# A change to a kernel

A Trainium2 kernel in Tile. Each change is traced through the code before it is run; then its result is given, and at the end why.

## The inputs

From the reference program:

~~~python
D_MODEL = 1024
BATCH = 1
SEQ = 1024
DEPTH = 2
N_EVEN = (DEPTH + 1) // 2
N_ODD = DEPTH // 2
CHUNK = 64
EPS = 1e-6
RET_HEADS = 4
RET_DV = D_MODEL // 2 // RET_HEADS
RET_DK = RET_DV
ROPE_BASE = 10000.0
GLA_HEADS = 4
GLA_DV = D_MODEL // 2 // GLA_HEADS
GLA_DK = GLA_DV // 2
GLA_RANK = 16
GLA_TAU = 16.0
AB_SIZES = (RET_HEADS * RET_DK, RET_HEADS * RET_DK, RET_HEADS * RET_DV, RET_HEADS * RET_DV,
            GLA_HEADS * GLA_DK, GLA_HEADS * GLA_DK, GLA_HEADS * GLA_DV, GLA_HEADS * GLA_DV,
            GLA_RANK)
AB_IN = sum(AB_SIZES)
HGRN_DK = 128
HGRN_HEADS = D_MODEL // HGRN_DK
HGRN_DV = D_MODEL // HGRN_HEADS
C_IN = 4 * D_MODEL
D_FF = ((8 * D_MODEL // 3 + 255) // 256) * 256
N_EXPERTS = 8
TOP_K = 2
EXPERT_FF = 7 * D_MODEL // 2
OUT_SCALE = (2 * DEPTH) ** -0.5
kernel_name = "hybrid_retnet_gla_hgrn2_moe_trunk"
_drawn_inputs = setup_inputs
def setup_inputs(seed: int = 0) -> dict:
    key = jax.random.key(seed)
    ks = jax.random.split(key, 24)
    f32 = jnp.float32
    def nrm(k, shape, scale):
        return jax.random.normal(k, shape, f32) * scale
    def gain(k, shape):
        return 1.0 + 0.02 * jax.random.normal(k, shape, f32)
    ds = D_MODEL ** -0.5
    return {
        "x": nrm(ks[0], (BATCH, SEQ, D_MODEL), 1.0),
        "positions": jnp.broadcast_to(jnp.arange(SEQ, dtype=jnp.int32), (BATCH, SEQ)),
        "norm_mix_g": gain(ks[1], (DEPTH, D_MODEL)),
        "norm_ffn_g": gain(ks[2], (DEPTH, D_MODEL)),
        "final_norm_g": gain(ks[3], (D_MODEL,)),
        "ab_w_in": nrm(ks[4], (N_EVEN, D_MODEL, AB_IN), ds),
        "gla_w_a2": nrm(ks[5], (N_EVEN, GLA_RANK, GLA_HEADS * GLA_DK), GLA_RANK ** -0.5),
        "gla_b_a2": nrm(ks[6], (N_EVEN, GLA_HEADS * GLA_DK), 0.1),
        "ret_norm_g": gain(ks[7], (N_EVEN, RET_DV)),
        "gla_norm_g": gain(ks[8], (N_EVEN, GLA_DV)),
        "ab_w_out": nrm(ks[9], (N_EVEN, D_MODEL, D_MODEL), ds * OUT_SCALE),
        "ffn_w_gate": nrm(ks[10], (N_EVEN, D_MODEL, D_FF), ds),
        "ffn_w_up": nrm(ks[11], (N_EVEN, D_MODEL, D_FF), ds),
        "ffn_w_down": nrm(ks[12], (N_EVEN, D_FF, D_MODEL), D_FF ** -0.5 * OUT_SCALE),
        "hgrn_lb_logits": nrm(ks[13], (DEPTH, HGRN_HEADS * HGRN_DK), 0.1),
        "c_w_in": nrm(ks[14], (N_ODD, D_MODEL, C_IN), ds),
        "hgrn_norm_g": gain(ks[15], (N_ODD, HGRN_DV)),
        "c_w_out": nrm(ks[16], (N_ODD, D_MODEL, D_MODEL), ds * OUT_SCALE),
        "moe_router": nrm(ks[17], (N_ODD, D_MODEL, N_EXPERTS), ds),
        "moe_w_gate": nrm(ks[18], (N_ODD, N_EXPERTS, D_MODEL, EXPERT_FF), ds),
        "moe_w_up": nrm(ks[19], (N_ODD, N_EXPERTS, D_MODEL, EXPERT_FF), ds),
        "moe_w_down": nrm(ks[20], (N_ODD, N_EXPERTS, EXPERT_FF, D_MODEL), EXPERT_FF ** -0.5 * OUT_SCALE),
    }
def setup_inputs(seed=0):
    import zlib
    import numpy as np
    out = dict(_drawn_inputs(seed))
    spreads = {}
    factors = {'norm_mix_g': 2.733,
     'final_norm_g': 8.992,
     'gla_b_a2': 3.401,
     'ret_norm_g': 22.076,
     'gla_norm_g': 22.535,
     'hgrn_lb_logits': 6.533,
     'hgrn_norm_g': 26.876,
     'norm_ffn_g': 8.0}
    for name, (base, spread) in spreads.items():
        noise = np.random.default_rng([zlib.crc32(name.encode()), seed]).standard_normal(out[name].shape)
        drawn = base * np.exp(spread * noise) if base else spread * noise
        out[name] = __import__('jax').numpy.asarray(drawn.astype(out[name].dtype))
    for name, factor in factors.items():
        out[name] = (out[name] * factor).astype(out[name].dtype)
    return out
~~~

## The kernel

This version passes the check below. Parts that the changes do not touch are left out, as marked.

~~~python
import math
from contextlib import ExitStack, contextmanager
import numpy as np
import concourse.bass as bass
import concourse.tile as tile
from concourse import mybir
from concourse.masks import make_identity
F32 = mybir.dt.float32
F32R = mybir.dt.float32r
I32 = mybir.dt.int32
U32 = mybir.dt.uint32
U8 = mybir.dt.uint8
AF = mybir.ActivationFunctionType
OP = mybir.AluOpType
PSUM = bass.MemoryType.PSUM
T = 1024
D = 1024
HT = 512
P = 128
KB = D // P
D_FF = 2816
E_FF = 3584
N_EXP = 8
CAP = 288
TR = 96
CAPS = (256, 288, 284, 280, 272, 264, 256, 256)
BASE = [sum(CAPS[:r]) for r in range(N_EXP + 1)]
N_MAIN = BASE[N_EXP]
MAX_MORE = 3
N_X = 7
N_ROWS = N_MAIN + N_X * CAP
I_MORE = N_EXP * CAP
I_SPARE = I_MORE + N_X * CAP
N_IDX = -(-(I_SPARE + 2 * T) // P) * P
TILES_SEEN = 6
EPS = 1e-6
LEVELS = (1, 2, 4, 8, 16, 32, 64)
BUFS = {"s": 2, "row": 2, "vg": 4, "xr": 3, "hn": 4, "mxl": 2}
C_DEC, C_QDEC, C_KDEC, C_INV, C_BEF, C_MASK = 0, 512, 1024, 1028, 1029, 1157
N_MASK = P + 64 * 7
def shape_constants():
# ... lines 42 to 51 left out
    qdec = np.tile(np.exp((j[None, :] + 1.0) * lg[:, None]).reshape(1, -1), (P, 1))
# ... lines 53 to 55 left out
    f32 = np.concatenate([(dec * sc).reshape(P, -1), qdec, kdec * sc,
                          np.tile(inv, 2)[:, None],
# ... lines 58 to 60 left out
class Trunk:
    def __init__(self, tc, ins, consts, scratch, out):
        self.tc, self.nc = tc, tc.nc
        self.i, self.c, self.s, self.out = ins, consts, scratch, out
        self.n = 0
        self.late = []
        self.hold = ()
    def nm(self, base):
        self.n += 1
        return f"{base}{self.n}"
    def pool(self, name, bufs=1, psum=False, **kw):
        kw |= dict(space=PSUM) if psum else {}
        return self.tc.tile_pool(name=self.nm(name), bufs=bufs, reuse_waits="tile", **kw)
    def t(self, pool, shape, tag, bufs=None, dt=F32):
        return pool.tile(shape, dt, name=self.nm(tag), tag=tag, bufs=bufs or BUFS.get(tag))
    def pj(self, shape):
        return self.t(self.pp, shape, "pj")
    def dn(self, shape):
        return self.t(self.pp, shape, "dn")
    def defer(self, ticks, f, *a):
        self.late.append([ticks, f, a])
    def tick(self):
        for e in self.late:
            e[0] -= 1
        go = [e for e in self.late if e[0] <= 0]
        self.late = [e for e in self.late if e[0] > 0]
        with self.tc.issue_after(self.last_mm.ins):
            for _, f, a in go:
                f(*a)
    def flush(self):
        while self.late:
            self.tick()
    def bcast_rows(self, ap, n, parts=P):
        return bass.AP(tensor=ap.tensor, offset=ap.offset, ap=[[0, parts], [1, n]])
    def unit(self, src, pool=None):
        nc = self.nc
        if pool is None:
            pool = self.wps[self.wn % len(self.wps)]
            self.wn += 1
        wp, nst, nhl = pool
        shape = [P, src.shape[1], src.shape[2]]
        st = self.t(wp if nst else self.wps[0][0], shape, "wst", nst or self.wps[0][1])
        nc.sync.dma_start(st, src)
        hi, lo = (self.t(wp, shape, t, nhl, F32R) for t in ("whi", "wlo"))
        with ExitStack() as behind:
            for ins in self.hold:
                behind.enter_context(self.tc.issue_after(ins.ins))
            act = nc.scalar.activation(hi, st, AF.Copy)
            dve = nc.vector.tensor_tensor(lo, st, hi.bitcast(F32), op=OP.subtract)
        self.mark = act, dve
        return hi, lo
    def piece(self, w, c0, n=256, rows=4):
        wv = w.rearrange("(k p) c -> p k c", p=P)
        return [self.unit(wv[:, k:k + rows, c0:c0 + n]) for k in range(0, KB, rows)]
    def mm3(self, ps, l, r, start, stop):
        mm = self.nc.tensor.matmul
        mm(ps, l[0], r[0], start=start, stop=False)
        mm(ps, l[0], r[1], start=False, stop=False)
        self.last_mm = mm(ps, l[1], r[0], start=False, stop=stop)
    def fm(self, pc, banks, xs):
        for u in range(2):
            for b in range(2):
                for n, x in enumerate(xs):
                    for k in range(4):
                        w = [a[:, k, b * P:(b + 1) * P] for a in pc[u]]
                        self.mm3(banks[b][n], w, [a[:, 4 * u + k, :] for a in x],
                                 u == 0 and k == 0, u == 1 and k == 3)
    def tm(self, ps, x, t, pc, order=None):
        rows = KB // len(pc)
        order = order or range(KB)
        for k in order:
            s = slice(t * P, (t + 1) * P)
            self.mm3(ps, [a[:, k, s] for a in x], [a[:, k % rows, :] for a in pc[k // rows]],
                     k == order[0], k == order[-1])
    def rstd(self, ss, n, parts=P):
        nc = self.nc
        r = self.t(self.cp, [P, 4], "rstd", 6)[:parts, :n]
        nc.gpsimd.tensor_scalar(r, ss, 1.0, EPS, op0=OP.mult, op1=OP.add)
        self.last_pow = nc.gpsimd.tensor_tensor(r, r, self.mhalf[:parts, :n], op=OP.pow)
        return r
    def norm_rows(self, pool, tag, h, gain, parts=P):
        nc = self.nc
        hn = self.t(pool, [P, D], tag)[:parts]
        ss = self.t(self.cp, [P, 1], "ss1", 4)[:parts]
        nc.scalar.activation(hn, h, AF.Square, scale=1.0 / 32.0, accum_out=ss)
        r = self.rstd(ss, 1, parts)
        nc.vector.scalar_tensor_tensor(hn, h, r, gain[:parts], op0=OP.mult, op1=OP.mult)
        return hn
    def rows_to_fm(self, ptile, rows, dst, t, blocks=((0, 4, 1.0), (4, 4, 1.0))):
        nc = self.nc
        for b, n, gain in blocks:
            ps = ptile([P, 4, P])[:, :n, :]
            for k in range(n):
                nc.tensor.transpose(ps[:, k, :], rows[:, (b + k) * P:(b + k + 1) * P], self.ident)
            hi, lo = (a[:, b:b + n, t * P:(t + 1) * P] for a in dst)
            nc.scalar.activation(hi, ps, AF.Copy, scale=gain)
            nc.vector.scalar_tensor_tensor(lo, ps, gain, hi.bitcast(F32), op0=OP.mult, op1=OP.subtract)
    def half(self):
        return tuple(self.t(self.hnp, [P, KB, HT], t, 2, F32R) for t in ("xhi", "xlo"))
    def gain_rows(self, pool, tag, ap):
        g = self.t(pool, [P, D], tag)
        self.nc.sync.dma_start(g, self.bcast_rows(ap, D))
        return g
    def build(self, upto=9):
        nc, tc = self.nc, self.tc
        with ExitStack() as ctx:
# ... lines 167 to 170 left out
            self.ident = cp.tile([P, P], F32, name="ident")
            make_identity(nc, self.ident)
            self.mhalf = cp.tile([P, 4], F32, name="mhalf")
# ... lines 174 to 193 left out
    def small_loads(self):
        nc, cp, i = self.nc, self.cp, self.i
        self.hgain = cp.tile([P, 3], F32, name="hgain")
        for n, k in enumerate(("ret_norm_g", "gla_norm_g", "hgrn_norm_g")):
            nc.sync.dma_start(self.hgain[:, n:n + 1], i[k].rearrange("o p -> p o"))
        self.lgt = cp.tile([P, 2, 8], F32, name="lgt")
        nc.sync.dma_start(self.lgt, i["hgrn_lb_logits"].rearrange("l (h p) -> p l h", p=P))
    def lower_bound(self):
        nc, cp, lgt = self.nc, self.cp, self.lgt
        m = cp.tile([P, 8], F32, name="lbm")
        nc.vector.tensor_tensor(m, lgt[:, 0], lgt[:, 1], op=OP.max)
        e = cp.tile([P, 2, 8], F32, name="lbe")
# ... lines 206 to 210 left out
        self.lb = cp.tile([P, 8], F32, name="lb")
        nc.vector.tensor_tensor(self.lb, e[:, 1], m, op=OP.mult)
        self.oml = cp.tile([P, 8], F32, name="oml")
        nc.vector.tensor_scalar(self.oml, self.lb, -1.0, 1.0, op0=OP.mult, op1=OP.add)
        self.omls = cp.tile([P, 8], F32, name="omls")
        nc.vector.tensor_scalar(self.omls, self.oml, P ** -0.5, None, op0=OP.mult)
    @contextmanager
    def mix_pool(self, layer):
        with self.pool("att") as self.ap:
            self.layer = layer
            self.mk = self.ap.tile([P, N_MASK], U8, name=f"mk{layer}")
            self.A = [self.ap.tile([P, 8, P], F32, name=f"A{layer}_{n}", tag=f"A{n}") for n in range(2)]
            yield
    def att_consts(self):
        nc = self.nc
        mf = self.t(self.ap, [P, N_MASK], "row", 1 + self.layer)
        nc.sync.dma_start(mf, self.c["f32"][:, C_MASK:])
        nc.gpsimd.tensor_copy(self.mk, mf)
        for a in self.A:
            nc.gpsimd.memset(a, 0.0)
    def qk(self):
        return self.t(self.ap, [P, T], "qk", (4, 5)[self.layer])
    def qq(self):
        return self.t(self.ap, [P, 2, T + T // 2], "qq", 2 - self.layer)
    def proj_fm(self, w, c0, x, evac):
        pc = self.piece(w, c0)
        banks = [[self.pj([P, HT]) for _ in range(2)] for _ in range(2)]
        self.fm(pc, banks, x)
        evac(banks)
    def proj_tm(self, w, c0, x, dst, func, pc=None):
        pc = pc or self.piece(w, c0)
        for t in range(8):
            ps = self.pj([P, 256])
            self.tm(ps, x[t // 4], t % 4, pc)
            self.nc.scalar.activation(dst[t // 4][:, t % 4, :], ps, func)
    def vg(self):
        return [self.t(self.ap, [P, 4, 256], "vg", 4) for _ in range(2)]
    def ck(self, t, c):
        return t[:, c * P:(c + 1) * P]
    def scores_gated(self, units):
        nc = self.nc
        def rows():
            for u in units:
                for Q, p0, p1, a in u["Q"]:
                    yield u, Q, p0, p1, self.A[a]
        def mask(a, n, shape):
            m = self.mk[:, a:a + n]
            return m[:, None, :].to_broadcast([P] + shape) if len(shape) == 2 else \
                m.rearrange("p (b i) -> p b i", i=shape[2])[:, None, :, :].to_broadcast([P] + shape)
        for u in units:
            u["t"], u["o"] = u["f"], 0
        for u, Q, p0, p1, _ in rows():
# ... lines 263 to 268 left out
        for u, Q, _, _, A in rows():
            for hb in range(2):
                ps = self.dn([P, 4, P])
                for c4 in range(4):
                    c = 4 * hb + c4
                    nc.tensor.matmul(ps[:, c4, :], self.ck(u["K"], c), self.ck(Q, c), start=True, stop=True)
                nc.vector.copy_predicated(A[:, 4 * hb:4 * hb + 4, :], mask(0, P, [4, P]), ps)
        for n, s in enumerate(LEVELS):
            nb = 64 // s
            M = P - s if s >= 32 else P
            m0 = P + 64 * n
            if n == 1:
                for u, Q, _, _, A in rows():
                    for hb in range(2):
                        ps = self.dn([P, 4, 2, 32, 2])
                        for c4 in range(4):
                            c = 4 * hb + c4
# ... lines 286 to 294 left out
            elif n:
                for u in units:
                    h = len(u["Q"])
                    for hb in range(h):
                        cs = range(8 // h * hb, 8 // h * (hb + 1))
                        ps = self.dn([P, len(cs), h, nb, s])
                        Qv = u["QQ"][:, :, :T].rearrange("p a (c b t i) -> p a c b t i", c=8, t=2, i=s)
                        for c in cs:
                            nc.tensor.matmul(ps[:M, c - cs[0]], u["K"][:, c * P:c * P + M], Qv[:, :, c, :, 1, :],
                                             start=True, stop=True)
                        for i, (_, _, _, a) in enumerate(u["Q"]):
                            Av = self.A[a].rearrange("p c (b t i) -> p c b t i", t=2, i=s)[:M, cs[0]:cs[-1] + 1, :, 1, :]
                            nc.vector.copy_predicated(Av, mask(m0, 64, [len(cs), nb, s])[:M], ps[:M, :, i])
            for u in units:
                blocks = T // (2 * s)
# ... lines 310 to 318 left out
                nc.vector.tensor_tensor(Kv, Kv, tv[:, :, 1:2].to_broadcast([P, blocks, s]), op=OP.mult)
                nt = u["f"][:, u["o"]:u["o"] + blocks] if n else u["T"]
                u["o"] += blocks if n else 0
                nc.vector.tensor_tensor(nt, tv[:, :, 0], tv[:, :, 1], op=OP.mult)
                u["t"] = nt
    def keys_to_rows(self, src, scale=1.0):
        nc = self.nc
        dst = self.t(self.ap, [P, 8, P], "kt", 1 + self.layer)
        for hb in range(2):
            ps = self.dn([P, 4, P])
            for c in range(4):
                nc.tensor.transpose(ps[:, c, :], self.ck(src, 4 * hb + c), self.ident)
            nc.scalar.activation(dst[:, 4 * hb:4 * hb + 4, :], ps, AF.Copy, scale=scale)
        return dst
    def state(self):
        return self.t(self.ap, [P, 8, P], "s", 2)
    def states(self, KT, V, vc, decay):
        nc = self.nc
        S = self.state()
        for cb in range(2):
            kv = self.dn([P, 4, P])
            for c4 in range(4 - cb):
                c = 4 * cb + c4
                nc.tensor.matmul(kv[:, c4], KT[:, c, :], V[cb][:, c4, vc], start=True, stop=True)
                if c == 0:
                    nc.vector.tensor_copy(S[:, 1, :], kv[:, 0])
                else:
                    nc.vector.scalar_tensor_tensor(S[:, c + 1, :], S[:, c, :], decay(c), kv[:, c4],
                                                   op0=OP.mult, op1=OP.add)
        return S
    def heads_out(self, heads, V, G, sink):
        nc, ap = self.nc, self.ap
        for hb in range(2):
            ost = self.t(ap, [P, 4, 256], "row", 1 + self.layer)
            for a, (A, inter) in enumerate(heads):
                vc = slice(P * a, P * a + P)
                ps = self.dn([P, 4, P])
                ss = self.t(self.cp, [P, 4], "ss4", 4)
                for c4 in range(4):
                    c = 4 * hb + c4
                    it = inter(c) if c else []
                    nc.tensor.matmul(ps[:, c4, :], A[:, c, :], V[hb][:, c4, vc], start=True, stop=not it)
                    for n, (l, r) in enumerate(it):
                        nc.tensor.matmul(ps[:, c4, :], l, r, start=False, stop=n == len(it) - 1)
                for c4 in range(4):
                    nc.scalar.activation(ost[:, c4, vc], ps[:, c4, :], AF.Square, scale=P ** -0.5,
                                         accum_out=ss[:, c4:c4 + 1])
                r = self.rstd(ss, 4)
                for c4 in range(4):
                    nc.vector.scalar_tensor_tensor(ost[:, c4, vc], ps[:, c4, :], r[:, c4:c4 + 1], G[hb][:, c4, vc],
                                                   op0=OP.mult, op1=OP.mult)
            sink(hb, ost)
    def to_dram(self, col):
        od = self.s["o"].rearrange("(t p) d -> p t d", p=P)
        def sink(hb, ost):
            self.nc.gpsimd.dma_start(od[:, 4 * hb:4 * hb + 4, col:col + 256], ost)
        return sink
    def o_halves(self, spans, blocks):
        oT = [self.half(), self.half()]
        for t in range(8):
            o = self.qk()
            for a, b in spans:
                self.nc.sync.dma_start(o[:, a:b], self.s["o"][t * P:(t + 1) * P, a:b])
            self.rows_to_fm(self.dn, o, oT[t // 4], t % 4, blocks)
        return oT
    def to_halves(self, oT, k0, gain):
        nc = self.nc
        def sink(hb, ost):
            for b in range(2):
                ps = self.dn([P, 4, P])
                for t in range(4):
                    nc.tensor.transpose(ps[:, t, :], ost[:, t, b * P:(b + 1) * P], self.ident)
                hi, lo = (a[:, k0 + b, :].rearrange("p (t i) -> p t i", t=4) for a in oT[hb])
                nc.scalar.activation(hi, ps, AF.Copy, scale=gain)
                nc.vector.scalar_tensor_tensor(lo, ps, gain, hi.bitcast(F32), op0=OP.mult, op1=OP.subtract)
        return sink
    def ab_consts(self):
        nc, ap, cp = self.nc, self.ap, self.cp
        cst = ap.tile([P, C_INV + 1], F32, name="rcst")
        nc.sync.dma_start(cst, self.c["f32"][:, :C_INV + 1])
        wa2 = cp.tile([16, 256], F32, name="wa2")
        nc.sync.dma_start(wa2, self.i["gla_w_a2"][0])
        ba2 = cp.tile([P, 2], F32, name="ba2")
        nc.sync.dma_start(ba2, self.i["gla_b_a2"].rearrange("o (b p) -> p (o b)", p=P))
        return cst, wa2, ba2
    def mix_ab(self, x):
        nc, tc, ap = self.nc, self.tc, self.ap
        w = self.i["ab_w_in"][0]
        for t in range(8):
# ... lines 408 to 413 left out
            hn = self.norm_rows(ap, "s", h, g)
            self.rows_to_fm(self.dn, hn, x[t // 4], t % 4)
        G = self.vg()
        bt = ap.tile([P, 8, 16], F32, name="bt")
# ... lines 418 to 431 left out
        for hf in range(2):
            ps = self.dn([P, 4, P])
            for t in range(4):
                nc.tensor.transpose(ps[:16, t, :], bt[:, 4 * hf + t, :], self.ident)
# ... lines 436 to 441 left out
        def ev_q(banks):
            for b in range(2):
                for hf in range(2):
                    for a in range(2):
                        r = slice(64 * a, 64 * a + 64)
                        nc.vector.tensor_copy(qs[b][r, a, hf * HT:(hf + 1) * HT], banks[b][hf][r])
        def ev_k(banks):
            for b in range(2):
                for hf in range(2):
                    nc.scalar.activation(ks[b][:, hf * HT:(hf + 1) * HT], banks[b][hf], AF.Copy, scale=64 ** -0.5)
# ... lines 452 to 454 left out
        with tc.manual_schedule(engines={mybir.EngineType.Activation}):
            for pr in (1, 0):
                fs[pr] = self.qk()
                for hf in range(2):
                    f = fs[pr][:, hf * HT:(hf + 1) * HT]
                    ps = self.dn([P, HT])
                    nc.tensor.matmul(ps, wa2[:, pr * P:(pr + 1) * P], ba[:16, hf * HT:(hf + 1) * HT], start=True, stop=True)
                    z = self.t(ap, [P, HT], "t2" if hf else "tt", 2)
                    nc.scalar.activation(z, ps, AF.Abs, bias=ba2[:, pr:pr + 1])
                    nc.vector.tensor_scalar(f, ps, ba2[:, pr:pr + 1], 0.0, op0=OP.add, op1=OP.min)
# ... lines 465 to 474 left out
        for pr in (1, 0):
            u = dict(QQ=qs[pr], Q=[(qs[pr][:, a], 64 * a, 64 * a + 64, a) for a in range(2)],
                     K=ks[pr], f=fs[pr], T=self.t(ap, [P, HT], "tt", 2))
            self.scores_gated([u])
            V = self.vg()
            self.proj_tm(w, 2560 + 256 * pr, x, V, AF.Copy)
            if pr == 0:
                G = self.vg()
                self.proj_tm(w, 3072, x, G, AF.Silu)
            KT = self.keys_to_rows(ks[pr])
            S = self.state()
            for c in range(7):
                kv = self.dn([P, 2, P])
                nc.tensor.matmul(kv, KT[:, c, :], V[c // 4][:, c % 4, :], start=True, stop=True)
                for a in range(2):
                    r = slice(64 * a, 64 * a + 64)
                    if c == 0:
                        nc.vector.tensor_copy(S[r, 1, :], kv[r, a, :])
                    else:
                        nc.vector.scalar_tensor_tensor(S[r, c + 1, :], S[r, c, :], u["t"][r, c:c + 1], kv[r, a, :],
                                                       op0=OP.mult, op1=OP.add)
# ... lines 496 to 499 left out
        for pr in range(2):
            Q, K = self.qq(), [self.qk() for _ in range(2)]
            Q = [Q[:, a, :T] for a in range(2)]
            for base, dst in ((0, Q), (512, K)):
                def ev(X, dst=dst):
                    for hf in range(2):
                        s = slice(hf * HT, (hf + 1) * HT)
                        for b in range(2):
                            t = self.t(ap, [P, HT], "t2", 2)
                            nc.vector.tensor_tensor(dst[b][:, s], X[b][hf], cos[:, s], op=OP.mult)
                            for a in range(2):
                                i, o = slice(64 * a, 64 * a + 64), slice(64 - 64 * a, 128 - 64 * a)
                                nc.vector.tensor_tensor(t[o], X[b][hf][i], sin[i, s], op=OP.mult)
                            nc.gpsimd.tensor_tensor(dst[b][:, s], dst[b][:, s], t, op=OP.add)
                self.proj_fm(w, base + 256 * pr, x, ev)
            for a in range(2):
                hd = 2 * pr + a
                for hb in range(2):
                    ps = self.dn([P, 4, P])
                    for c4 in range(4):
                        c = 4 * hb + c4
# ... lines 521 to 525 left out
            V, G = self.vg(), self.vg()
            self.proj_tm(w, 1024 + 256 * pr, x, V, AF.Copy)
            heads = []
            for a in range(2):
                hd = 2 * pr + a
                KT = self.keys_to_rows(K[a], kdec[:, hd:hd + 1])
                S = self.states(KT, V, slice(P * a, P * a + P), lambda c, hd=hd: self.c["cdec"][hd])
# ... lines 533 to 540 left out
    def rotary_tables(self, inv):
# ... lines 542 to 565 left out
        for off, dst, r in ((0.0, sin, r), (math.pi / 2, cos, nh)):
# ... lines 567 to 576 left out
            for hf in range(2):
                for a in range(2):
                    src = nl if a and not off else r
                    nc.sync.dma_start(dst[64 * a:64 * a + 64, hf * HT:(hf + 1) * HT], src[64 * hf:64 * hf + 64, :])
        return cos, sin
    def mix_c(self, x, pc):
# ... lines 583 to 585 left out
        for pr in range(4):
            def vgp(which, pc=None):
                t = self.vg()
                self.proj_tm(w, (2048, 3072)[which] + 256 * pr, x, t, (AF.Copy, AF.Silu)[which], pc)
                return t
            if pr == 0:
                V = vgp(0, pc)
                self.att_consts()
                G = vgp(1)
            QQ = self.qq()
            us = [dict(QQ=QQ[:, a:a + 1], Q=[(QQ[:, a], 0, P, a)], K=self.qk(), f=self.qk(),
                       T=self.t(ap, [P, HT], "tt", 2)) for a in range(2)]
            def ev_q(banks):
                for b in range(2):
                    for hf in range(2):
                        nc.scalar.activation(QQ[:, b, hf * HT:(hf + 1) * HT], banks[b][hf], AF.Silu)
            def ev_f(banks):
                for b in range(2):
                    h = 2 * pr + b
                    for hf in range(2):
                        f, k = (us[b][n][:, hf * HT:(hf + 1) * HT] for n in ("f", "K"))
                        nc.scalar.activation(f, banks[b][hf], AF.Sigmoid)
                        nc.scalar.activation(k, banks[b][hf], AF.Sigmoid, scale=-1.0)
                        nc.vector.tensor_scalar(f, f, self.oml[:, h:h + 1], self.lb[:, h:h + 1],
                                                op0=OP.mult, op1=OP.add)
                        nc.vector.tensor_scalar(k, k, self.omls[:, h:h + 1], None, op0=OP.mult)
# ... lines 612 to 614 left out
            if pr:
                V = vgp(0)
            heads = []
            for a in range(2):
                u = us[a]
                S = self.states(self.keys_to_rows(u["K"]), V, slice(P * a, P * a + P),
                                lambda c, u=u: u["t"][:, c:c + 1])
                heads.append((self.A[a], lambda c, u=u, S=S: [(self.ck(u["Q"][0][0], c), S[:, c, :])]))
            if pr:
                G = vgp(1)
# ... lines 625 to 629 left out
    def outproj(self, w, src, oT, w2, pairs, done):
        nc = self.nc
        wv = w.rearrange("(k p) c -> p k c", p=P)
        wu = [[None] * 4 for _ in range(2)]
        for i, k in enumerate(pairs):
            for n in range(2):
                wu[n][k] = self.unit(wv[:, 2 * k:2 * k + 2, n * HT:(n + 1) * HT], self.wps[0] if i < 2 else w2)
        order = [2 * k + b for k in pairs for b in range(2)]
        for t in range(8):
            h = self.t(self.op, [P, D], "h", 6)
            nc.sync.dma_start(h, src[t * P:(t + 1) * P, :])
            for n in range(2):
# ... lines 642 to 644 left out
                nc.vector.tensor_tensor(hc, hc, ps, op=OP.add)
            self.tick()
            self.defer(1, done, h, t)
    def outproj_ab(self, oT, w2):
        nc = self.nc
        g = self.gain_rows(self.op, "gain", self.i["norm_ffn_g"][0])
        x = [None, None]
        def place(hn, t):
            if t % 4 == 0:
                x[t // 4] = self.half()
            self.rows_to_fm(self.dn, hn, x[t // 4], t % 4)
        def done(h, t):
            nc.gpsimd.dma_start(self.s["h0"][t * P:(t + 1) * P, :], h)
            hn = self.norm_rows(self.op, "hn", h, g)
            self.defer(max(1, 4 * (t // 4) + 3 - t), place, hn, t)
        self.outproj(self.i["ab_w_out"][0], self.i["x"][0], oT, w2, (0, 2, 3, 1), done)
        self.flush()
        return x
    def outproj_c(self, oT, w2):
# ... lines 664 to 667 left out
        def done(h, t):
            nc.gpsimd.dma_start(self.s["h2"][t * P:(t + 1) * P, :], h)
            hn = self.norm_rows(self.op, "hn", h, g)
            nc.gpsimd.dma_start(self.s["hn2"][t * P:(t + 1) * P, :], hn)
            self.route(hn, t)
        self.outproj(self.i["c_w_out"][0], self.s["h1"], oT, w2, (0, 1, 2, 3), done)
        self.flush()
        self.route_end()
    def ffn(self, x):
        nc, i = self.nc, self.i
        wg, wu, wd = (i[k][0] for k in ("ffn_w_gate", "ffn_w_up", "ffn_w_down"))
        wd = wd.rearrange("(f p) c -> p f c", p=P)
        NF2 = D_FF // 256
        with self.pool("ffn") as fp:
            g = self.gain_rows(fp, "gain", i["norm_mix_g"][1])
            def finish(h, dst, t):
                hn = self.norm_rows(fp, "hn", h, g)
                self.rows_to_fm(self.dn, hn, dst, t)
            for hf in range(2):
                hid = []
                for f2 in range(NF2):
                    ht = self.t(fp, [P, 2, HT], "hid", NF2)
                    banks = []
                    for w in (wg, wu):
# ... lines 692 to 694 left out
                    for b in range(2):
                        nc.scalar.activation(ht[:, b, :], banks[0][b][0], AF.Silu)
                        nc.vector.tensor_tensor(ht[:, b, :], ht[:, b, :], banks[1][b][0], op=OP.mult)
                    hid.append(ht)
                    self.tick()
                x[hf] = self.half()
                hs = []
                for u in range(4):
# ... lines 703 to 705 left out
                    hs.append(h)
                acc = [(self.dn if n > 3 else self.pj)([P, HT]) for n in range(8)]
                for f2 in range(NF2):
                    hh, hl = (self.t(fp, [P, 2, HT], t, 2, F32R) for t in ("hh", "hl"))
                    nc.scalar.activation(hh, hid[f2], AF.Copy)
                    nc.vector.tensor_tensor(hl, hid[f2], hh.bitcast(F32), op=OP.subtract)
                    for b in range(2):
                        f = 2 * f2 + b
                        wt = self.unit(wd[:, f:f + 1, :])
                        for u in range(4):
                            for n in range(2):
                                self.mm3(acc[2 * u + n], [a[:, b, u * P:(u + 1) * P] for a in (hh, hl)],
                                         [a[:, 0, n * HT:(n + 1) * HT] for a in wt], f == 0, f == 2 * NF2 - 1)
                    self.tick()
                if hf:
                    pc = self.piece(i["c_w_in"][0], 2048)
                for u in range(4):
                    r0 = hf * HT + u * P
                    for n in range(2):
                        hc = hs[u][:, n * HT:(n + 1) * HT]
                        nc.vector.tensor_tensor(hc, hc, acc[2 * u + n], op=OP.add)
                    nc.gpsimd.dma_start(self.s["h1"][r0:r0 + P, :], hs[u])
                    self.defer(1 + u, finish, hs[u], x[hf], u)
            self.flush()
        return pc
    def router_setup(self):
        nc, cp = self.nc, self.rp
        r = self.r = {}
        r["w"] = cp.tile([P, KB, N_EXP], F32, name="wr")
        nc.gpsimd.dma_start(r["w"], self.i["moe_router"][0].rearrange("(k p) e -> p k e", p=P))
        r["before"] = cp.tile([P, P], F32, name="before")
        nc.gpsimd.dma_start(r["before"], self.c["f32"][:, C_BEF:C_BEF + P])
        r["ones"] = cp.tile([P, P], F32, name="ones")
        nc.vector.memset(r["ones"], 1.0)
        self.iota8 = cp.tile([P, N_EXP], F32, name="iota8")
        nc.gpsimd.iota(self.iota8, pattern=[[1, N_EXP]], base=0, channel_multiplier=0,
                       allow_small_or_imprecise_dtypes=True)
        self.tok = cp.tile([P, 8], I32, name="tok")
        nc.gpsimd.iota(self.tok, pattern=[[P, 8]], base=0, channel_multiplier=1)
        self.spare = cp.tile([P, 8, 2], F32, name="spare")
        nc.gpsimd.iota(self.spare, pattern=[[P, 8], [T, 2]], base=I_SPARE, channel_multiplier=1,
                       allow_small_or_imprecise_dtypes=True)
        r["cum"] = cp.tile([P, N_EXP], F32, name="cum")
        nc.vector.memset(r["cum"], 0.0)
        self.rows = cp.tile([P, 8, 2], I32, name="rows")
        self.pick = cp.tile([P, 3, 8, 2], F32, name="pick")
        z = cp.tile([P, N_IDX // P], I32, name="zidx")
# ... lines 753 to 755 left out
    def route(self, hn, t):
        nc, tc, r, cp = self.nc, self.tc, self.r, self.rp
        hT = self.t(self.op, [P, KB, P], "kt", 2)
        for b in range(2):
            ps = self.dn([P, 4, P])
            for k in range(4):
                nc.tensor.transpose(ps[:, k, :], hn[:, (4 * b + k) * P:(4 * b + k + 1) * P], self.ident)
            if b:
                nc.scalar.activation(hT[:, 4 * b:4 * b + 4, :], ps, AF.Copy)
            else:
                nc.vector.tensor_copy(hT[:, 4 * b:4 * b + 4, :], ps)
        ps = self.dn([P, 2, N_EXP])
        for k in range(KB):
            nc.tensor.matmul(ps[:, 0, :], hT[:, k, :], r["w"][:, k, :], start=k == 0, stop=k == KB - 1)
# ... lines 770 to 784 left out
        nc.tensor.matmul(ps[:, 1, :], r["before"], oh, start=True, stop=False)
        nc.tensor.matmul(ps[:, 1, :], r["ones"], r["cum"], start=False, stop=True)
        nc.vector.tensor_copy(pos, ps[:, 1, :])
        nc.vector.tensor_tensor(r["cum"], r["cum"], oh, op=OP.add)
        for n, o in enumerate((oh1, oh2)):
            nc.vector.scalar_tensor_tensor(jk, o, 1.0, pos, op0=OP.mult, op1=OP.mult, accum_out=pp[:, n:n + 1])
        nc.vector.scalar_tensor_tensor(sp, ef, float(CAP), pp, op0=OP.mult, op1=OP.add)
# ... lines 792 to 798 left out
    def unordered(self, ins, others, why):
        for o in others:
            self.tc.declare_no_dep(ins.ins, o.ins, reason=why)
        others.append(ins)
    def where(self, out, cond, a, b):
        nc = self.nc
        w = self.t(self.rp, [P] + list(b.shape)[1:], f"wh{len(b.shape)}", 2)[:b.shape[0]]
        nc.vector.tensor_tensor(w, a, b, op=OP.subtract)
        nc.vector.tensor_tensor(w, w, cond, op=OP.mult)
        return nc.vector.tensor_tensor(out, w, b, op=OP.add)
    def first_expert(self):
        nc, cp, r = self.nc, self.rp, self.r
        ps = self.dn([P, N_EXP])
        nc.tensor.matmul(ps, r["ones"], r["cum"], start=True, stop=True)
        s = cp.tile([P, 3, N_EXP], F32, name="few")
        key, mx, self.head = (s[:, n, :] for n in range(3))
        ix = cp.tile([P, N_EXP], U32, name="fewix")
# ... lines 816 to 818 left out
        self.order1 = cp.tile([1, 1], I32, name="order1")
# ... lines 820 to 823 left out
    def load_index(self, ap):
        return self.nc.values_load(ap, engines={mybir.EngineType.SP}, min_val=0, max_val=N_EXP - 1,
                                   skip_runtime_bounds_check_because=WHY)
    def rank(self):
        nc, cp, r = self.nc, self.rp, self.r
        ps = self.dn([P, N_EXP])
        nc.tensor.matmul(ps, r["ones"], r["cum"], start=True, stop=True)
        s = cp.tile([P, 7, N_EXP], F32, name="rank")
# ... lines 832 to 836 left out
        ix = cp.tile([P, N_EXP], U32, name="rankix")
        nc.vector.max_index(ix, srt, key)
        nc.vector.tensor_copy(order, ix)
        self.ordn = cp.tile([1, N_EXP], I32, name="ordn")
        nc.vector.tensor_copy(self.ordn, ix[0:1, :])
        nc.vector.tensor_scalar(srt[:, 0:1], srt[:, 0:1], HEAD, None, op0=OP.subtract)
        q = cp.tile([P, 4, 16], F32, name="q")
# ... lines 844 to 848 left out
        for n in range(1, N_EXP):
            nc.vector.tensor_scalar(w, ef, order[:, n:n + 1], float(n), op0=OP.is_equal, op1=OP.mult)
            nc.vector.tensor_tensor(rk, rk, w, op=OP.add)
        for n in range(N_EXP):
            nc.vector.tensor_scalar(w, rk, float(n), float(CAPS[n]), op0=OP.is_equal, op1=OP.mult)
            nc.vector.tensor_tensor(ca, ca, w, op=OP.add)
            if n:
                nc.vector.tensor_scalar(w, rk, n - 0.5, float(CAPS[n - 1]), op0=OP.is_ge, op1=OP.mult)
                nc.vector.tensor_tensor(ba, ba, w, op=OP.add)
        self.rk = rk
        self.over = cp.tile([P, 16], F32, name="over")
        nc.vector.tensor_tensor(self.over, pos, ca, op=OP.subtract)
        self.ov = cp.tile([P, 16], F32, name="ov")
        nc.vector.tensor_scalar(self.ov, self.over, 0.0, None, op0=OP.is_ge)
        nc.vector.tensor_tensor(ba, ba, pos, op=OP.add)
        nc.vector.scalar_tensor_tensor(self.rowf.rearrange("p t n -> p (t n)"), self.ov, float(N_MAIN), ba,
                                       op0=OP.mult, op1=OP.add)
        eg = cp.tile([P, 8, 4], F32, name="eg")
        nc.vector.tensor_copy(eg[:, :, 0:2], rk.rearrange("p (t n) -> p t n", n=2))
        nc.vector.tensor_copy(eg[:, :, 2:4], self.gate)
        nc.sync.dma_start(self.s["eg"].rearrange("(t p) n -> p t n", p=P), eg)
        nc.vector.memset(xt, 0.0)
        for m in range(MAX_MORE):
            for n in range(N_EXP):
                nc.vector.memset(th[:, n:n + 1], 8.0 * (CAPS[n] + m * CAP) + 0.5)
            nc.vector.tensor_tensor(th, srt, th, op=OP.is_ge)
            nc.vector.tensor_tensor(xt, xt, th, op=OP.add)
        nc.vector.memset(one, 1.0)
        nc.vector.tensor_tensor_scan(run, one, xt, 0.0, op0=OP.mult, op1=OP.add)
        self.xn = cp.tile([1, N_EXP], I32, name="xn")
        nc.vector.tensor_copy(self.xn, run[0:1, :])
    def route_end(self):
        nc, cp, r = self.nc, self.rp, self.r
        self.gate = cp.tile([P, 8, 2], F32, name="gate")
        e = cp.tile([P, 8, 3], F32, name="ge")
        for n in range(2):
            nc.vector.tensor_tensor(e[:, :, n], self.pick[:, 0, :, n], self.pick[:, 0, :, 0], op=OP.subtract)
        nc.scalar.activation(e[:, :, 0:2], e[:, :, 0:2], AF.Exp)
        nc.vector.tensor_tensor(e[:, :, 2], e[:, :, 0], e[:, :, 1], op=OP.add)
        nc.vector.reciprocal(e[:, :, 2], e[:, :, 2])
        for n in range(2):
            nc.vector.tensor_tensor(self.gate[:, :, n], e[:, :, n], e[:, :, 2], op=OP.mult)
        self.rowf = cp.tile([P, 8, 2], F32, name="rowf")
    def expert_weights(self, e):
        return [self.i[k][0, bass.ds(e, 1)].rearrange("o a b -> (o a) b")
                for k in ("moe_w_gate", "moe_w_up", "moe_w_down")]
    @contextmanager
    def expert_pool(self):
        with self.pool("mx") as self.mp, self.pool("w2") as w2:
            wps = self.wps
            self.wps = [wps[0], wps[0], (w2, 2, 2)]
            yield
            self.wps = wps
    def moe(self):
        nc, tc = self.nc, self.tc
        last = N_EXP - 1
        with self.expert_pool():
            e = self.e1
            x = self.tokens(e * CAP, CAPS[0])
            self.defer(2, self.rank)
            for r in range(N_EXP):
                w = self.expert_weights(e)
                if r == last:
                    self.precombine_later(BASE[last])
                hid = self.gate_up(x, w)
                ix = x[2]
                if r < last:
                    e = self.load_index(self.ordn[0:1, r + 1:r + 2])
                    x = self.tokens(e * CAP, CAPS[r + 1])
                    self.down(hid, w, self.store_rows(BASE[r]))
                else:
                    self.down(hid, w, self.last_rows(ix, last), now=True)
        nx = nc.values_load(self.xn[0:1, 7:8], min_val=0, max_val=N_X, skip_runtime_bounds_check_because=WHY)
        with tc.If(nx > 0):
            with self.expert_pool():
                self.further_tiles(nx)
            self.combine()
    def whole_expert(self, idx0, row0, cap, e):
        w = self.expert_weights(e)
        x = self.tokens(idx0, cap)
        self.down(self.gate_up(x, w), w, self.store_rows(row0), now=True)
    def tokens(self, idx0, cap):
        nc, mp = self.nc, self.mp
        xh, xl = (self.t(mp, [P, KB, CAP], t, 2, F32R)[:, :, :cap] for t in ("mxh", "mxl"))
        tr = P if cap <= 2 * P else TR
        cuts = [(a, min(tr, cap - a)) for a in range(0, cap, tr)]
        nr = len(cuts)
        ix = self.t(mp, [P, 3], "ix", 2, I32)
        nc.sync.dma_start(ix[:tr, :nr], self.s["idx"][bass.ds(idx0, nr * tr), :].rearrange("(j p) o -> p (j o)", p=tr))
        ixs = []
        for j, (a, n) in enumerate(cuts):
            ixs.append((a, n, ix[:n, j:j + 1]))
            xr = self.t(mp, [P, D], "xr", 3)[:n, :]
            nc.gpsimd.indirect_dma_start(out=xr, out_offset=None, in_=self.s["hn2"],
                                         in_offset=bass.IndirectOffsetOnAxis(ap=ix[:n, j:j + 1], axis=0))
            for b in range(2):
                ps = self.pj([P, 4, P])[:, :, :n]
                for k in range(4):
                    nc.tensor.transpose(ps[:, k, :], xr[:, (4 * b + k) * P:(4 * b + k + 1) * P], self.ident[:n, :n])
                hi = xh[:, 4 * b:4 * b + 4, a:a + n]
                nc.scalar.activation(hi, ps, AF.Copy)
                nc.vector.tensor_tensor(xl[:, 4 * b:4 * b + 4, a:a + n], ps, hi.bitcast(F32), op=OP.subtract)
        return xh, xl, ixs
    def gate_up(self, x, w):
        nc, mp = self.nc, self.mp
        NF = E_FF // P
        cap = x[0].shape[2]
        hh, hl = (self.t(mp, [P, NF, CAP], t, 1, F32R)[:, :, :cap] for t in ("mhh", "mhl"))
        for f2 in range(NF // 2):
            banks = []
            for wm in w[:2]:
                bk = [[self.pj([P, CAP])[:, :cap]] for _ in range(2)]
                self.fm(self.piece(wm, 256 * f2), bk, [x[:2]])
                banks.append(bk)
            for b in range(2):
                f = 2 * f2 + b
                t = self.t(mp, [P, CAP], "sl", 3)[:, :cap]
                nc.scalar.activation(t, banks[0][b][0], AF.Silu)
                nc.vector.tensor_tensor(t, t, banks[1][b][0], op=OP.mult)
                act = nc.scalar.activation(hh[:, f, :], t, AF.Copy)
                dve = nc.vector.tensor_tensor(hl[:, f, :], t, hh[:, f, :].bitcast(F32), op=OP.subtract)
            self.mark = act, dve
            self.tick()
        return hh, hl, x[2]
    def down(self, hid, w, sink, now=False):
        nc, mp = self.nc, self.mp
        NF = E_FF // P
        cap = hid[0].shape[2]
        cuts = [c[:2] for c in hid[2]]
        wd = w[2].rearrange("(f p) c -> p f c", p=P)
        def rows(ch, yT):
            for j, (a, n) in enumerate(cuts):
                ps = self.pj([P, 4, P])[:n]
                for d in range(4):
                    nc.tensor.transpose(ps[:, d, :], yT[:, d, a:a + n], self.ident)
                sink(ch, j, a, n, ps.rearrange("p d c -> p (d c)"))
        copies = ()
        for ch in range(2):
            acc = [self.dn([P, CAP])[:, :cap] for _ in range(4)]
            for fg in range(NF // 2):
                self.hold = copies if fg else ()
                wt = self.unit(wd[:, 2 * fg:2 * fg + 2, ch * HT:(ch + 1) * HT])
                self.hold = ()
                for b in range(2):
                    f = 2 * fg + b
                    for d in range(4):
                        self.mm3(acc[d], [a[:, b, d * P:(d + 1) * P] for a in wt], [a[:, f, :] for a in hid[:2]],
                                 f == 0, f == NF - 1)
                self.tick()
            yT = self.t(mp, [P, 4, CAP], "yT", 2)[:, :, :cap]
            copies = [nc.scalar.activation(yT[:, d, :], acc[d], AF.Copy) if d % 2 else
                      nc.vector.tensor_copy(yT[:, d, :], acc[d]) for d in range(4)]
            if now and ch:
                rows(ch, yT)
            else:
                self.defer(2, rows, ch, yT)
        if now:
            self.flush()
    def store_rows(self, row0):
        def sink(ch, j, a, n, ps):
            nc = self.nc
            y = self.t(self.mp, [P, HT], "y", 3)[:n, :]
            nc.scalar.activation(y, ps, AF.Copy)
            nc.gpsimd.dma_start(self.s["ys"][bass.ds(row0 + a, n), ch * HT:(ch + 1) * HT], y)
        return sink
    def precombine_later(self, bound):
        nc, mp, cp = self.nc, self.mp, self.rp
        self.fgain = self.gain_rows(mp, "gain", self.i["final_norm_g"])
        rf = self.rowf
        m, gm = (cp.tile([P, 8, 2], F32, name=n) for n in ("rowm", "gatem"))
        rc = cp.tile([P, 8, 2], I32, name="rowc")
        nc.vector.tensor_scalar(m, rf, float(bound), None, op0=OP.is_lt)
        nc.vector.tensor_tensor(gm, self.gate, m, op=OP.mult)
        nc.vector.tensor_scalar(rc, rf, float(bound - 1), None, op0=OP.min)
        def load(t):
            a = self.t(mp, [P, KB * CAP], "mxh", 2)
            b = self.t(mp, [P, KB * CAP], "mxl", 2)
            h, ys, o = a[:, :D], (a[:, D:2 * D], b[:, :D]), b[:, D:2 * D]
            nc.sync.dma_start(h, self.s["h2"][t * P:(t + 1) * P, :])
            for n in range(2):
                nc.gpsimd.indirect_dma_start(out=ys[n], out_offset=None, in_=self.s["ys"][:bound, :],
                                             in_offset=bass.IndirectOffsetOnAxis(ap=rc[:, t, n:n + 1], axis=0))
            self.defer(1 if t < 5 else 5, add, t, h, ys, o)
        def add(t, h, ys, o):
            act, dve = self.mark
            with self.tc.issue_after(dve.ins), self.tc.issue_after(act.ins):
                for n in range(2):
                    nc.vector.scalar_tensor_tensor(h, ys[n], gm[:, t, n:n + 1], h, op0=OP.mult, op1=OP.add)
                nc.gpsimd.dma_start(self.s["acc"][t * P:(t + 1) * P, :], h)
                ss = self.t(cp, [P, 1], "ss1", 4)
                nc.scalar.activation(o, h, AF.Square, scale=1.0 / 32.0, accum_out=ss)
                nc.vector.scalar_tensor_tensor(o, h, self.rstd(ss, 1), self.fgain, op0=OP.mult, op1=OP.mult)
            nc.gpsimd.dma_start(self.out[0, t * P:(t + 1) * P, :], o)
        for t, n in enumerate((3, 5, 7, 9, 11, 13, 18, 25)):
            self.defer(n, load, t)
    def last_rows(self, ixs, e):
        nc, mp, cp = self.nc, self.mp, self.rp
        acc, gs, dst, sums, done = [], [], [], [], []
        out = self.out[0]
        slot = cp.tile([P, 3], F32, name="slot")
        nc.gpsimd.iota(slot, pattern=[[8 * ixs[0][1], 3]], base=0, channel_multiplier=8,
                       allow_small_or_imprecise_dtypes=True)
        def add(ch, j, n, ps):
            a = acc[j][:, ch * HT:(ch + 1) * HT]
            o = self.t(mp, [P, HT], "y", 3)[:n, :]
            nc.vector.scalar_tensor_tensor(a, ps, gs[j], a, op0=OP.mult, op1=OP.add)
            nc.scalar.activation(o, a, AF.Square, scale=1.0 / 32.0, accum_out=sums[j][:, ch:ch + 1])
            return a
        def sink(ch, j, _, rows, ps):
            gain = self.fgain[:rows, ch * HT:(ch + 1) * HT]
            if ch == 0:
                a = self.t(mp, [P, D], "xr", 3)[:rows, :]
                off = bass.IndirectOffsetOnAxis(ap=ixs[j][2], axis=0)
                nc.gpsimd.indirect_dma_start(out=a, out_offset=None, in_=self.s["acc"], in_offset=off)
                eg = self.t(cp, [P, 4], "egr", 3)[:rows, :]
                nc.gpsimd.indirect_dma_start(out=eg, out_offset=None, in_=self.s["eg"], in_offset=off)
                g = self.t(cp, [P, 4], "gr", 3)[:rows, :]
                for n in range(2):
                    nc.vector.scalar_tensor_tensor(g[:, n:n + 1], eg[:, n:n + 1], float(e), eg[:, 2 + n:3 + n],
                                                   op0=OP.is_equal, op1=OP.mult)
                nc.vector.tensor_tensor(g[:, 2:3], g[:, 0:1], g[:, 1:2], op=OP.add)
                nc.vector.tensor_tensor(g[:, 3:4], slot[:rows, j:j + 1], self.srt[:rows, e:e + 1], op=OP.is_ge)
                d = self.t(cp, [P, 1], "dst", 3, I32)[:rows, :]
                nc.vector.tensor_copy(g[:, 0:1], ixs[j][2])
                nc.vector.scalar_tensor_tensor(d, g[:, 3:4], 4.0 * T, g[:, 0:1], op0=OP.mult, op1=OP.add)
                acc.append(a)
                gs.append(g[:, 2:3])
                dst.append(d)
                sums.append(self.t(cp, [P, 3], "sums", 3)[:rows, :])
                a = add(ch, j, rows, ps)
                nc.vector.tensor_tensor(a, a, gain, op=OP.mult)
                return
            a = add(ch, j, rows, ps)
            ss = sums[j]
            nc.gpsimd.tensor_tensor(ss[:, 2:3], ss[:, 0:1], ss[:, 1:2], op=OP.add)
            r = self.rstd(ss[:, 2:3], 1, rows)
            nc.scalar.activation(acc[j][:, :HT], acc[j][:, :HT], AF.Copy, scale=r)
            nc.vector.scalar_tensor_tensor(a, a, r, gain, op0=OP.mult, op1=OP.mult)
            st = nc.gpsimd.indirect_dma_start(
                out=out, out_offset=bass.IndirectOffsetOnAxis(ap=dst[j][:, :1], axis=0), in_=acc[j], in_offset=None,
                bounds_check=T - 1, oob_is_err=False)
            self.unordered(st, done, "a token has one row in an expert")
        return sink
    def further_tiles(self, nx):
        nc, tc = self.nc, self.tc
        last = N_EXP - 1
        e = self.load_index(self.ordn[0:1, last:last + 1])
        self.whole_expert(e * CAP, BASE[last], CAPS[last], e)
        with self.pool("ft") as fp:
            base = fp.tile([P, N_EXP], F32, name="xbase")
            nc.vector.tensor_tensor(base, self.run, self.xt, op=OP.subtract)
            rowx, w = (fp.tile([P, 16], F32, name=n) for n in ("rowx", "xw"))
            nc.vector.memset(rowx, 0.0)
            for n in range(N_EXP):
                nc.vector.tensor_scalar(w, self.rk, float(n), base[:, n:n + 1], op0=OP.is_equal, op1=OP.mult)
                nc.vector.tensor_tensor(rowx, rowx, w, op=OP.add)
            nc.vector.scalar_tensor_tensor(rowx, rowx, float(CAP), self.over, op0=OP.mult, op1=OP.add)
            nc.vector.tensor_scalar(w, rowx, float(N_MAIN), None, op0=OP.add)
            rows = self.rows.rearrange("p t n -> p (t n)")
            self.where(rows, self.ov, w, self.rowf.rearrange("p t n -> p (t n)"))
            nc.vector.tensor_scalar(w, rowx, float(I_MORE), None, op0=OP.add)
            dst = fp.tile([P, 16], I32, name="xdst")
# ... lines 1111 to 1118 left out
            z = fp.tile([P, HT], F32, name="zrow")
# ... lines 1120 to 1124 left out
            s = fp.tile([1, 3, N_EXP], F32, name="xef")
# ... lines 1126 to 1133 left out
            xe = fp.tile([1, 8], I32, name="xe")
# ... lines 1135 to 1154 left out
WHY = "made on the chip from counts of at most 1024 tokens"
HEAD = 65536.0
SCRATCH = {"o": ([T, D], F32), "h0": ([T, D], F32), "h1": ([T, D], F32), "h2": ([T, D], F32), "hn2": ([T, D], F32),
           "acc": ([T, D], F32), "eg": ([T, 4], F32), "idx": ([N_IDX, 1], I32), "ys": ([N_ROWS, D], F32)}
_INS = ['x', 'positions', 'norm_mix_g', 'norm_ffn_g', 'final_norm_g', 'ab_w_in', 'gla_w_a2', 'gla_b_a2', 'ret_norm_g',
        'gla_norm_g', 'ab_w_out', 'ffn_w_gate', 'ffn_w_up', 'ffn_w_down', 'hgrn_lb_logits', 'c_w_in', 'hgrn_norm_g',
        'c_w_out', 'moe_router', 'moe_w_gate', 'moe_w_up', 'moe_w_down']
def kernel(**inputs):
# ... lines 1163 to 1167 left out
    for name, a in [(n, np.ascontiguousarray(inputs[n])) for n in _INS] + [("f32c", f32c)]:
        arrays[f"in_{name}_dram"] = a
        ins[name] = nc.dram_tensor(f"in_{name}_dram", a.shape, mybir.dt.from_np(a.dtype), kind="ExternalInput").ap()
    scratch = {n: nc.dram_tensor(f"scr_{n}", s, d, kind="Internal").ap() for n, (s, d) in SCRATCH.items()}
    out = nc.dram_tensor("out_0_dram", [1, T, D], F32, kind="ExternalOutput").ap()
# ... lines 1173 to 1177 left out
~~~

## The check

Each version is built for the chip and then run in the instruction-level simulator with its race detector on. The run must end, and the outputs must be finite and agree with the reference within bounds. A version can fail by a data race, a semaphore race, a deadlock, NaN or inf, wrong values, a read of memory that it has not written, or a refusal by the build. The simulator fills memory that was never written with NaN and refuses most reads of bytes that still belong to an earlier tile. Tile gives a tile its slot at its first write; tiles of one tag take their slots in the order in which the code first writes them, while other ready work may be reordered; a deadlock over slots is found when the kernel is built.

## Change 1, to the kernel above

~~~diff
--- before.py
+++ after.py
@@ -976,6 +976,25 @@
         cap = hid[0].shape[2]
         cuts = [c[:2] for c in hid[2]]
         wd = w[2].rearrange("(f p) c -> p f c", p=P)
+        if len(cuts) <= 2:
+            for ch in range(2):
+                acc = [self.dn([P, HT])[:n] for _, n in cuts]
+                for fg in range(NF // 2):
+                    wt = self.unit(wd[:, 2 * fg:2 * fg + 2, ch * HT:(ch + 1) * HT])
+                    for b in range(2):
+                        f = 2 * fg + b
+                        for j, (a, n) in enumerate(cuts):
+                            self.mm3(acc[j], [x[:, f, a:a + n] for x in hid[:2]], [x[:, b, :] for x in wt],
+                                     f == 0, f == NF - 1)
+                    self.tick()
+                for j, (a, n) in enumerate(cuts):
+                    if now and ch:
+                        sink(ch, j, a, n, acc[j])
+                    else:
+                        self.defer(3, sink, ch, j, a, n, acc[j])
+            if now:
+                self.flush()
+            return
         def rows(ch, yT):
             for j, (a, n) in enumerate(cuts):
                 ps = self.pj([P, 4, P])[:n]
~~~

### Trace

1. The diff has one hunk, in `down`. When `len(cuts) <= 2`, a new branch runs and returns.
 - Accumulators: per column half `ch`, one `dn` PSUM tile per token cut instead of four `[P, CAP]` tiles.
 - Matmuls: the operands are swapped. `hid` is stationary and the weight unit is moving.
 - Removed on this path: `yT`, the `pj` transposes, `copies` and `self.hold`.
 - Sinks: they read `acc[j]` directly, deferred 3 ticks instead of 2.

2. Which experts take the branch? `tokens` sets `tr = P if cap <= 2 * P else TR`. Cap 256 gives cuts (0,128) and (128,128). Cap 264 gives 96, 96 and 72, which is three cuts. With CAPS = (256, 288, 284, 280, 272, 264, 256, 256), the branch is taken at r = 0, 6 and 7, and by `whole_expert(e * CAP, BASE[last], CAPS[last], e)`. `cuts = [c[:2] for c in hid[2]]` yields pairs (a, n), which is how the branch unpacks them.

3. Are the matmul operands right? The stationary operand is `x[:, f, a:a + n]`, which is [128 hidden, 128 tokens]. The moving operand is `wt[..][:, b, :]`, which is [128 hidden, 512], since the unit is `wd[:, 2*fg:2*fg+2, ch*HT:(ch+1)*HT]`. The Trainium skill gives a matmul as lhsT.T @ rhs, so the output is [128 tokens, 512 columns], the shape of `acc[j]`. It is 2 KiB per partition, exactly one bank, and 512 is the permitted moving width.
 - Dtypes: both operands are F32R, from `mhh`/`mhl` and `whi`/`wlo`. `ffn` already feeds a 512-wide F32R unit as moving operand, with F32R stationary slices.
 - `mm3` forms hi·hi, hi·lo and lo·hi, which is symmetric under the swap.
 - First trip fg=0, b=0: f=0, start on both banks. Middle trip fg=7: f=14 and 15, no flags. Last trip fg=13, b=1: f=27=NF-1, stop. So 28 blocks of 128 cover 3584.
 - Each accumulator is its own tile in its own bank, so one group's start does not clear the other's bits, although the two groups interleave.

4. Are there enough `dn` slots, or is there a slot cycle? `ch=0` takes two tiles, and their readers are traced at tick 3 of `ch=1`. By then `ch=1` has first written two more, so four are live. The `bufs` line of `pp` is in the omitted part of `build`. However, `ffn` holds `acc = [(self.dn if n > 3 else self.pj)([P, HT]) for n in range(8)]`, four `dn` tiles accumulating at once, and the old branch also held four. Four therefore fit.
 - Do other `dn` users intrude in those three ticks? `rank` is deferred 2 ticks before the r=0 `gate_up`, so it runs at tick 2 of that `gate_up`, before `down`. `load` and `add` take no PSUM.
 - After r=0, the `ch=1` sinks run at tick 3 of `gate_up` for r=1. The next four `dn` tiles are wanted only after its 14 ticks.
 - Before r=6, the r=5 accumulators have been copied into `yT`, and the deferred `rows` use `pj`.
 There is no cycle.

5. Does the later sink let `ys` be gathered before it is stored? For r=6, `self.defer(3, sink, ...)` for `ch=1` is appended in `down`. `precombine_later` then appends `load(0)` with 3 ticks. Both reach zero at tick 3 of the last `gate_up`. `go = [e for e in self.late if e[0] <= 0]` keeps list order, so both sinks and their `ys` DMAs are traced before `load(0)` gathers `self.s["ys"][:bound, :]`. The r=6 rows end at BASE[7], which is the bound, so the ranges overlap and the tracked dependency makes the gather wait. A delay of 4 would have reversed this; 3 does not.

6. Is `acc` in DRAM complete when the last expert's sink gathers it? Counting from the last `gate_up`: `load(7)` fires at tick 25, and its `add` is deferred 5, to tick 30. `ch=0` of `down` ends at tick 28, so its sinks fire at tick 31. All eight `acc` stores are traced before `in_=self.s["acc"]`. `load(6)` at 18 gives its `add` at 23, and `load(5)` at 13 gives its `add` at 18, all earlier. `mxh`/`mxl` use keeps its tick numbers, since the branch still ticks 14 times per `ch`.

7. With `now`, do the `ch=1` sinks find their state? They index `acc[j]`, `gs[j]`, `dst[j]` and `sums[j]` for j=0 and 1. Both entries were appended in j order at tick 31, before the direct calls after tick 42. The sink's list named `acc` is the closure's own in `last_rows`, distinct from the PSUM list in `down`. Then `flush` finds nothing left on the main path.

8. Are the sink operands legal with `acc[j]` in place of `ps.rearrange(...)`? Both are [128, 512] F32 in PSUM with columns in order: the old one put block d at d*128. In `store_rows`, `nc.scalar.activation(y, ps, AF.Copy)` reads PSUM. In `last_rows`, `scalar_tensor_tensor(a, ps, gs[j], a, ...)` has one PSUM tensor, and its other tensor is in SBUF. GpSimd and DMA touch only `y`, `a` and the small tiles, never `acc[j]`.

9. What went with the removed lines? `self.hold` was set only for `unit` and returned to `()`. On the branch it stays `()`, the value from `__init__` or from the last old-path trip. The removed `copies` ordered only the `yT` copies against conversions. The PSUM reads after the last matmul remain tracked accesses. `self.mark` is set by every `unit`, so `add` still has a valid pair, and `last_mm` is set by `mm3` before each `tick`.

10. Could `y` or `xr` stall in a cycle? At tick 31 two `xr` tiles and two `y` tiles are written, with three slots each. `y` is released after its DMA or its Square; the `xr` tiles live to the final scatter, and no later `tokens` call on this path wants that tag. The DVE may sit waiting for the `acc` gather, but that depends only on adds already issued, not on later matmuls.

11. In `further_tiles`, `whole_expert` runs with `now=True`. `ch=0` sinks fire at tick 3 of `ch=1`, `ch=1` sinks at once, and `flush` closes. All of it lies inside the `If`. The rest of that function is partly left out, and nothing is assumed about it.

12. Weighing: no fault was found. The riskiest new access is the r=6 `ys` store tying with `load(0)` on tick 3, closed by the list order in `go`. Next is the four-deep `dn` use, closed by `ffn`'s four live tiles. The forecast is that the version passes.

Verdict before the run: it passes the check (chance of passing: 88 in 100).

### Result

The version passed the check.

## Why change 1 passed

A near version produced NaN or inf:

~~~text
NonfiniteError: scr_acc has 40960 nan elements, 31.25% of the runs that the gather moves
~~~

From that version to this one:

~~~diff
--- before.py
+++ after.py
@@ -989,5 +989,8 @@
                     self.tick()
                 for j, (a, n) in enumerate(cuts):
-                    sink(ch, j, a, n, acc[j])
+                    if now and ch:
+                        sink(ch, j, a, n, acc[j])
+                    else:
+                        self.defer(3, sink, ch, j, a, n, acc[j])
             if now:
                 self.flush()
~~~

The place most easily broken is the last expert's first sink. It gathers with `in_=self.s["acc"]`, and those rows are stored by `add`, itself deferred by ticks. Counting from the last `gate_up`, that loop gives ticks 1 to 14 and `ch=0` of `down` gives 15 to 28. `load(7)` fires at tick 25, and `self.defer(1 if t < 5 else 5, add, t, h, ys, o)` puts its `add` at tick 30. `self.defer(3, sink, ch, j, a, n, acc[j])` puts the `ch=0` sinks at tick 31, one tick after the final store.

The near version called `sink` directly after tick 28. Seven of the eight stores had been traced, the latest of them at tick 23; the store for t=7 had not. A gather traced earlier gets no dependency on it and reads scratch that was never written. The message says so: 40960 elements are 40 rows of 1024, and 31.25% makes the whole gather 131072 elements, 128 rows, one cut. That the 40 rows are among tokens 896 to 1023 is likely; the message names neither rows nor cut. The deciding rule, from the code, is that a deferred producer must be traced before its reader; NaN for unwritten memory is the simulator's rule.

On a chip. No chip run of this version is shown, and a pass in the simulator leaves that open.

The trace in hindsight. The forecast was right. Step 6 decided it: `add` for t=7 at tick 30, sinks at tick 31. That is exactly the order the near version lacked. Step 12 ranks the `ys` tie and the `dn` depth as the riskiest accesses and omits the one-tick margin of step 6, which is where the near version failed; the ranking is incomplete, though the fact was closed earlier. Step 4 rests on the omitted `bufs` of `pp`, inferred from the four `dn` tiles in `ffn`; the pass settles that the build found no slot deadlock. The tie in step 5 held in this run; a delay of 4 there is not run. Step 11 rested on partly omitted lines of `further_tiles`; the result does not say whether that `If` was entered.

To carry over. When a change moves a sink that reads DRAM filled by deferred work, count ticks from one origin for the last producer and the first reader, including producers that defer again, and confirm that the reader is traced later.
